# A change to a kernel

A Trainium2 kernel in Tile. Each change is traced through the code before it is run; then its result is given, and at the end why.

## The inputs

From the reference program:

~~~python
D_MODEL = 1024
BATCH = 1
SEQ = 1024
DEPTH = 1
MEM_LEN = 256
HG_HEADS = 4
HG_DK = 128
HG_DV = 128
HG_WIDTH = HG_HEADS * HG_DV
HG_CHUNK = 64
SG_GROUPS = 4
SG_DIM = 128
SG_WIDTH = SG_GROUPS * SG_DIM
SG_CHUNK = 128
MIX_WIDTH = HG_WIDTH + SG_WIDTH
IN_WIDTH = 4 * HG_WIDTH + 2 * SG_WIDTH
X_HEADS = 4
X_HEAD_DIM = D_MODEL // X_HEADS
D_FF = 2816
ALPHA = (2.0 * DEPTH) ** 0.25
BETA = (8.0 * DEPTH) ** -0.25
LN_EPS = 1e-5
kernel_name = "hybrid_hgrn2_sgu_macaron_deepnorm"
_drawn_inputs = setup_inputs
def setup_inputs(seed: int = 0) -> dict:
    key = jax.random.key(seed)
    ks = iter(jax.random.split(key, 48))
    L = DEPTH
    def nrm(shape, scale):
        return jax.random.normal(next(ks), shape, jnp.float32) * scale
    def gain(shape):
        return 1.0 + nrm(shape, 0.05)
    def bias(shape):
        return nrm(shape, 0.01)
    d_in = D_MODEL ** -0.5
    f_in = D_FF ** -0.5
    return {
        "x": nrm((BATCH, SEQ, D_MODEL), 1.0),
        "mem": nrm((BATCH, MEM_LEN, D_MODEL), 1.0),
        "ffn1_w_gate": nrm((L, D_MODEL, D_FF), d_in),
        "ffn1_w_up": nrm((L, D_MODEL, D_FF), d_in),
        "ffn1_w_down": nrm((L, D_FF, D_MODEL), f_in * BETA),
        "ln1_g": gain((L, D_MODEL)),
        "ln1_b": bias((L, D_MODEL)),
        "w_in": nrm((L, D_MODEL, IN_WIDTH), d_in),
        "hg_lb_logits": nrm((DEPTH + 1, HG_HEADS, HG_DK), 0.5),
        "hg_norm_g": gain((L, HG_DV)),
        "sg_ln_g": gain((L, SG_GROUPS, SG_DIM)),
        "sg_ln_b": bias((L, SG_GROUPS, SG_DIM)),
        "sg_w_s": nrm((L, SG_GROUPS, SG_CHUNK, SG_CHUNK), SG_CHUNK ** -0.5),
        "sg_b_s": gain((L, SG_GROUPS, SG_CHUNK)),
        "w_out": nrm((L, MIX_WIDTH, D_MODEL), (MIX_WIDTH ** -0.5) * BETA),
        "ln2_g": gain((L, D_MODEL)),
        "ln2_b": bias((L, D_MODEL)),
        "mem_ln_g": gain((L, D_MODEL)),
        "mem_ln_b": bias((L, D_MODEL)),
        "xa_w_q": nrm((L, D_MODEL, D_MODEL), d_in),
        "xa_w_k": nrm((L, D_MODEL, D_MODEL), d_in),
        "xa_w_v": nrm((L, D_MODEL, D_MODEL), d_in * BETA),
        "xa_w_o": nrm((L, D_MODEL, D_MODEL), d_in * BETA),
        "ln3_g": gain((L, D_MODEL)),
        "ln3_b": bias((L, D_MODEL)),
        "ffn2_w_gate": nrm((L, D_MODEL, D_FF), d_in),
        "ffn2_w_up": nrm((L, D_MODEL, D_FF), d_in),
        "ffn2_w_down": nrm((L, D_FF, D_MODEL), f_in * BETA),
        "ln4_g": gain((L, D_MODEL)),
        "ln4_b": bias((L, D_MODEL)),
    }
def setup_inputs(seed=0):
    import zlib
    import numpy as np
    out = dict(_drawn_inputs(seed))
    spreads = {}
    factors = {'ln1_b': 4.805,
     'hg_norm_g': 5.016,
     'sg_ln_g': 7.085,
     'sg_ln_b': 30.206,
     'sg_b_s': 5.238,
     'ln2_b': 5.637,
     'mem_ln_g': 8.0,
     'mem_ln_b': 41.0,
     'ln3_b': 5.657,
     'ln4_b': 5.86}
    for name, (base, spread) in spreads.items():
        noise = np.random.default_rng([zlib.crc32(name.encode()), seed]).standard_normal(out[name].shape)
        drawn = base * np.exp(spread * noise) if base else spread * noise
        out[name] = __import__('jax').numpy.asarray(drawn.astype(out[name].dtype))
    for name, factor in factors.items():
        out[name] = (out[name] * factor).astype(out[name].dtype)
    return out
~~~

## The kernel

This version passes the check below. Parts that the changes do not touch are left out, as marked.

~~~python
from contextlib import ExitStack
from functools import partial
import concourse.bass as bass
import concourse.tile as tile
from concourse import mybir
from concourse._compat import with_exitstack
F32 = mybir.dt.float32
F32R = mybir.dt.float32r
I32 = mybir.dt.int32
AF = mybir.ActivationFunctionType
ALU = mybir.AluOpType
AX = mybir.AxisListType
P = 128
D = 1024
T = 1024
KT = D // P
NT = T // P
HALF = T // 2
DFF = 2816
NF = DFF // P
MEM = 256
H = 4
CH = 128
ALPHA = 2.0 ** 0.25
EPS = 1e-5
LEVELS = [64, 32, 16, 8, 4, 2, 1]
@with_exitstack
def hybrid_layer_kernel(ctx: ExitStack, tc: tile.TileContext, a, out):
    nc = tc.nc
    PSUM = bass.MemoryType.PSUM
    const = ctx.enter_context(tc.tile_pool(name="const", bufs=1))
    xpool = ctx.enter_context(tc.tile_pool(name="xpool", bufs=1))
    wpool = ctx.enter_context(tc.tile_pool(name="wpool", bufs=5))
    gpool = ctx.enter_context(tc.tile_pool(name="gpool", bufs=22))
    small = ctx.enter_context(tc.tile_pool(name="small", bufs=8))
    psum = ctx.enter_context(tc.tile_pool(name="psum", bufs=1, space=PSUM))
    dram = ctx.enter_context(tc.tile_pool(name="dram", bufs=1, space=bass.MemoryType.DRAM))
    def gt(name, shape=(P, 1024), dtype=F32):
        return gpool.tile(list(shape), dtype, tag="g", name=name)
    def sm(name, shape):
        n = 1
        for d in shape[1:]:
            n *= d
        flat = small.tile([P, 24], F32, tag="sm", name=name)[:, 0:n]
        if len(shape) == 3:
            return flat.rearrange("p (i j) -> p i j", i=shape[1])
        return flat
    def ps_mm(name):
        return psum.tile([P, 512], F32, tag="mm", bufs=8, name=name)
    ps_tr = ps_mm
    flows = []
    def spawn(flow):
        if next(flow, StopIteration) is not StopIteration:
            flows.append(flow)
    def tick():
        flows[:] = [f for f in flows if next(f, StopIteration) is not StopIteration]
    def drain():
        while flows:
            tick()
    ident = const.tile([P, P], F32, name="ident")
    nc.gpsimd.memset(ident, 0.0)
    nc.gpsimd.affine_select(out=ident, in_=ident, compare_op=ALU.not_equal, fill=1.0,
                            base=0, pattern=[[-1, P]], channel_multiplier=1)
    mhalf = const.tile([P, 16], F32, name="mhalf")
    nc.gpsimd.memset(mhalf, -0.5)
    xh = [xpool.tile([P, KT, HALF], F32R, name=f"xh{i}") for i in range(2)]
    xl = [xpool.tile([P, KT, HALF], F32R, name=f"xl{i}") for i in range(2)]
    lops = dram.tile([7, NF // 2, P, HALF], F32, name="lops")
    rops = dram.tile([2, NF // 2, P, HALF], F32, name="rops")
    res = [dram.tile([T, D], F32, name=f"res{i}") for i in range(3)]
    def split(src, hi, lo):
        nc.scalar.activation(hi, src, AF.Copy)
        nc.vector.tensor_tensor(lo, src, hi.bitcast(F32), op=ALU.subtract)
    def load_raw(view, name):
        raw = wpool.tile([P] + list(view.shape[1:]), F32, tag="raw", bufs=3, name=f"{name}_r")
        nc.sync.dma_start(raw, view)
        return raw
    def split_w(raw, name):
        hi = wpool.tile(list(raw.shape), F32R, tag="whi", bufs=6, name=f"{name}_h")
        lo = wpool.tile(list(raw.shape), F32R, tag="wlo", bufs=5, name=f"{name}_l")
        split(raw, hi, lo)
        return hi, lo
    def load_split(view, name):
        return split_w(load_raw(view, name), name)
    def mm3(ps, lh, ll, rh, rl, first, last):
        nc.tensor.matmul(ps, lh, rh, start=first, stop=False)
        nc.tensor.matmul(ps, lh, rl, start=False, stop=False)
        nc.tensor.matmul(ps, ll, rh, start=False, stop=last)
    def wcol(w, c):
        return w[:, c * P:(c + 1) * P].rearrange("(kt p) c -> p kt c", p=P)
    def feat_part(ps, wt, half, t0, n):
        wh, wl = wt
        for k in range(KT):
            mm3(ps[:, t0:t0 + n], wh[:, k, :], wl[:, k, :], xh[half][:, k, t0:t0 + n],
                xl[half][:, k, t0:t0 + n], k == 0, k == KT - 1)
    def feat_group(wt, half, name):
        ps = ps_mm(name)
        feat_part(ps, wt, half, 0, HALF)
        return ps
    def to_xT(h_tile, tt, ks, name, keep=None):
        half, c0 = tt // 4, (tt % 4) * P
        for j in range(0, len(ks), 4):
            pt = ps_tr(f"pt_{name}_{j}")
            for q in range(4):
                nc.tensor.transpose(pt[:, q * P:(q + 1) * P],
                                    h_tile[:, (j + q) * P:(j + q + 1) * P], ident)
            k0 = ks[j]
            ptv = pt.rearrange("p (q t) -> p q t", q=4)
            split(ptv, xh[half][:, k0:k0 + 4, c0:c0 + P], xl[half][:, k0:k0 + 4, c0:c0 + P])
            if keep is not None:
                for i in range(2):
                    key = (k0 // 4, half, i)
                    if key not in keep:
                        keep[key] = gt(f"xf{k0 // 4}{half}{i}_{name}", (P, 2, HALF))
                    nc.scalar.activation(keep[key][:, :, c0:c0 + P], ptv[:, 2 * i:2 * i + 2, :], AF.Copy)
    def rsqrt_eps(dst, src, n, name, scale=None):
        ve = sm(f"ve_{name}", [P, n])
        if scale is None:
            nc.gpsimd.tensor_scalar(ve, src, EPS, None, op0=ALU.add)
        else:
            nc.gpsimd.tensor_scalar(ve, src, scale, EPS, op0=ALU.mult, op1=ALU.add)
        nc.gpsimd.tensor_tensor(dst, ve, mhalf[:, 0:n], op=ALU.pow)
    def load_bc(g, b, name):
        gb = gt(f"g_{name}")
        bb = gt(f"b_{name}")
        nc.sync.dma_start(gb, g.partition_broadcast(P))
        nc.sync.dma_start(bb, b.partition_broadcast(P))
        return gb, bb
    def layer_norm(y, gb, bb, name):
        stt = sm(f"st_{name}", [P, 2, 6])
        for j in range(2):
            nc.vector.bn_stats(stt[:, j, :], y[:, j * 512:(j + 1) * 512])
        mv = sm(f"mv_{name}", [P, 2])
        nc.vector.bn_aggr(mv, stt)
        rs = sm(f"rs_{name}", [P, 1])
        rsqrt_eps(rs, mv[:, 1:2], 1, name)
        nc.vector.scalar_tensor_tensor(y, y, mv[:, 0:1], gb, op0=ALU.subtract, op1=ALU.mult)
        nc.vector.scalar_tensor_tensor(y, y, rs[:, 0:1], bb, op0=ALU.mult, op1=ALU.add)
    def residual_norm(tt, lag, y, res_src, gb, bb, dst, make_xT, name, keep=None):
        r = gt(f"r_{name}")
        nc.sync.dma_start(r, res_src[tt * P:(tt + 1) * P, :])
        if isinstance(y, list):
            for dh in range(2):
                sl = slice(dh * 512, (dh + 1) * 512)
                nc.vector.scalar_tensor_tensor(r[:, sl], r[:, sl], ALPHA, y[dh], op0=ALU.mult, op1=ALU.add)
        else:
            nc.vector.scalar_tensor_tensor(r, r, ALPHA, y, op0=ALU.mult, op1=ALU.add)
        layer_norm(r, gb, bb, name)
        nc.sync.dma_start(dst[tt * P:(tt + 1) * P, :], r)
        if make_xT:
            for _ in range(lag):
                yield
            to_xT(r, tt, list(range(KT)), name, keep)
        yield
    def down_group(w, nk, grp, operand, res_src, gb, bb, dst, make_xT, name, keep=None):
        acc = {tt: [ps_mm(f"acc_{name}_{tt}_{dh}") for dh in range(2)] for tt in grp}
        for k in range(nk):
            wh, wl = load_split(w[k * P:(k + 1) * P, :], f"wd_{name}_{grp[0]}_{k}")
            ops = operand(grp, k)
            for tt in grp:
                oh, ol = ops[tt]
                for dh in range(2):
                    sl = slice(dh * 512, (dh + 1) * 512)
                    mm3(acc[tt][dh], oh, ol, wh[:, sl], wl[:, sl], k == 0, k == nk - 1)
            yield
        for i, tt in enumerate(grp):
            spawn(residual_norm(tt, 2 + i, acc[tt], res_src, gb, bb, dst, make_xT, f"{name}_{tt}", keep))
    def run(flow):
        for _ in flow:
            tick()
    def xT_operand(grp, k):
        return {tt: (xh[tt // 4][:, k, (tt % 4) * P:(tt % 4 + 1) * P],
                     xl[tt // 4][:, k, (tt % 4) * P:(tt % 4 + 1) * P]) for tt in grp}
    def half_sl(hf):
        return slice(hf * HALF, (hf + 1) * HALF)
    def x_combos(xf, name):
        tc_ = {p: [] for p in (4, 5, 6, 7)}
        for j in range(2):
# ... lines 179 to 183 left out
            for p, t in ((6, b22), (5, b11), (7, b12), (4, b21)):
                hi = gt(f"xc{p}h_{name}_{j}", (P, 2, HALF), F32R)
                lo = gt(f"xc{p}l_{name}_{j}", (P, 2, HALF), F32R)
                split(t, hi, lo)
                tc_[p].append((hi, lo))
        def rhs(p, k):
            if p in tc_:
                hi, lo = tc_[p][k // 2]
                return hi[:, k % 2, :], lo[:, k % 2, :]
            hf, kb = {1: (0, 0), 2: (0, 1), 3: (1, 1)}[p]
            return xh[hf][:, kb * 4 + k, :], xl[hf][:, kb * 4 + k, :]
        return rhs
    def w_combos(w, f1, f2, name):
# ... lines 197 to 204 left out
        s4 = wpool.tile([P, KT, P], F32R, tag="whi", bufs=6, name=f"{name}_4")
# ... lines 206 to 211 left out
    def strassen(wc, rhs, name):
# ... lines 213 to 215 left out
        def product(p):
            ps = ps_mm(f"st_{name}_{p}")
            wh, wl = wc[p]
            for k in range(4):
                rh, rl = rhs(p, k)
                mm3(ps, wh[:, k, :], wl[:, k, :], rh, rl, k == 0, k == 3)
            tick()
            return ps
        nc.scalar.activation(b0, product(1), AF.Copy)
        nc.vector.tensor_tensor(t0, b0, product(2), op=ALU.add)
        nc.scalar.activation(t1, product(3), AF.Copy)
        yield top, bot
        nc.scalar.activation(b1, product(5), AF.Copy)
        nc.vector.tensor_tensor(t1, t1, b1, op=ALU.add)
# ... lines 230 to 233 left out
        nc.vector.tensor_tensor(b0, b0, product(4), op=ALU.subtract)
        yield
    def ffn(wg, wu, wd, g, b, res_src, dst, make_xT, xf, name, fetch=None, between=(), before=None):
        wts = {}
        hts = {}
        def weights(f, i):
            if (f, i) not in wts:
                wts[f, i] = load_split(wcol((wg, wu)[i], f), f"w{'gu'[i]}_{name}_{f}")
            return wts[f, i]
        for f, hf in ((0, 0), (1, 0), (0, 1), (1, 1)):
            if (f, hf) == (0, 1):
                drain()
                if before is not None:
                    before()
            if hf == 0:
                hts[f] = gt(f"hb_{name}_{f}", (P, T))
            ps = [None, None]
            parts = 1 if fetch is None or f or hf else 2
            for part in range(parts):
                if fetch is not None and f == 0:
                    fetch(hf, part)
                for i in range(2):
                    if part == 0:
                        ps[i] = ps_mm(f"p{'gu'[i]}_{name}_{f}_{hf}")
                    feat_part(ps[i], weights(f, i), hf, part * HALF // parts, HALF // parts)
                    tick()
            s = hts[f][:, half_sl(hf)]
            nc.scalar.activation(s, ps[0], AF.Silu)
            nc.vector.scalar_tensor_tensor(s, ps[1], 0.5, s, op0=ALU.mult, op1=ALU.mult)
        store_h(0, [hts[i].rearrange("p (h t) -> p h t", h=2) for i in range(2)],
                [gt(f"hs_{name}_{i}", (P, 2, HALF)) for i in range(2)])
        rhs = None
        for i, stage in enumerate(between):
            if i == len(between) - 1:
                rhs = x_combos(xf, name)
            stage()
        rhs = rhs or x_combos(xf, name)
        for f in range(2, NF, 2):
            g2 = strassen(w_combos(wg, f, f + 1, f"wg_{name}_{f}"), rhs, f"g{name}_{f}")
            gts = next(g2)
            if f > 2:
                next(g2)
            u2 = strassen(w_combos(wu, f, f + 1, f"wu_{name}_{f}"), rhs, f"u{name}_{f}")
            uts = next(u2)
            if f == 2:
                next(g2)
            for t in gts:
                nc.scalar.activation(t, t, AF.Silu)
            next(u2)
            for i in range(2):
                nc.vector.scalar_tensor_tensor(gts[i], uts[i], 0.5, gts[i], op0=ALU.mult, op1=ALU.mult)
            store_h(f // 2, gts, uts)
        gb, bb = load_bc(g, b, name)
        down(wd, res_src, gb, bb, dst, make_xT, name)
    SLOT = {1: 0, 5: 1, 6: 2, 2: 3, 4: 4, 7: 5, 3: 6}
    def store_h(kp, h, tmp):
        a11, a21, a12, a22 = h[0][:, 0], h[0][:, 1], h[1][:, 0], h[1][:, 1]
        nc.vector.tensor_tensor(tmp[0][:, 0], a21, a22, op=ALU.add)
        nc.vector.tensor_tensor(tmp[0][:, 1], tmp[0][:, 0], a11, op=ALU.subtract)
        nc.vector.tensor_tensor(tmp[1][:, 0], a11, a21, op=ALU.subtract)
        nc.vector.tensor_tensor(tmp[1][:, 1], a12, tmp[0][:, 1], op=ALU.subtract)
        nc.sync.dma_start(lops[1:3, kp].rearrange("s p t -> p s t"), tmp[0])
        nc.sync.dma_start(lops[5:7, kp].rearrange("s p t -> p s t"), tmp[1])
        nc.sync.dma_start(lops[3:5, kp].rearrange("s p t -> p s t"), h[1])
        nc.sync.dma_start(lops[0, kp], a11)
    def down(wd, res_src, gb, bb, dst, make_xT, name):
# ... lines 300 to 303 left out
        def right(ps, k):
# ... lines 305 to 317 left out
            elif ps == (3, 7):
                r = wpool.tile([P, 2, HALF], F32, tag="raw", bufs=3, name=f"{n}_r")
                for i in range(2):
                    nc.sync.dma_start(r[:, i], wv[1 - i, k][:, HALF:])
                nc.vector.tensor_tensor(r[:, 1], r[:, 0], r[:, 1], op=ALU.subtract)
            else:
                r = load_raw(rops[1, k:min(k + 2, nk)].rearrange("k p d -> p k d"), n)
            return split_w(r, n)
        def left(ps, k):
            s0 = min(SLOT[p] for p in ps)
            src = lops[s0:s0 + 2, k] if len(ps) == 2 else lops[s0, k:min(k + 2, nk)]
            shape = (P, src.shape[0], HALF)
            raw, hi, lo = (gt(f"a{i}_{name}_{ps[0]}_{k}", shape, dt)
                           for i, dt in (("r", F32), ("h", F32R), ("l", F32R)))
            nc.sync.dma_start(raw, src.rearrange("s p t -> p s t"))
            split(raw, hi, lo)
            return hi, lo
        def products(*ps):
            banks = {p: [ps_mm(f"dp_{name}_{p}_{t}") for t in range(4)] for p in ps}
            for k in range(nk):
                i = k % 2 if len(ps) == 1 else 0
                if i == 0:
                    rh, rl = right(ps, k)
                    lh, ll = left(ps, k)
                for j, p in enumerate(ps):
                    r = i if len(ps) == 1 else j
                    l = i if len(ps) == 1 else SLOT[p] - min(SLOT[q] for q in ps)
                    for t in range(4):
                        ts = slice(t * P, (t + 1) * P)
                        mm3(banks[p][t], lh[:, l, ts], ll[:, l, ts], rh[:, r, :], rl[:, r, :],
                            k == 0, k == nk - 1)
                if len(ps) == 2 or i == 1:
                    tick()
            return [banks[p] for p in ps]
        def finish(half, tiles):
            for t in range(4):
                tt = half * 4 + t
                spawn(residual_norm(tt, 2 + t, tiles[t].rearrange("p h d -> p (h d)"), res_src, gb, bb,
                                    dst, make_xT, f"{name}_{tt}"))
        p1, p5 = products(1, 5)
        for t in range(4):
            nc.scalar.activation(top[t][:, 0], p1[t], AF.Copy)
        for t in range(4):
            nc.scalar.activation(bot[t][:, 1], p5[t], AF.Copy)
# ... lines 362 to 379 left out
    kv_dram = [dram.tile([2, P, 1024], F32, name=f"kv{i}") for i in range(2)]
    mT = {}
    def mem_norm():
        gb, bb = load_bc(a["mem_ln_g"][0], a["mem_ln_b"][0], "mem")
        mT["h"] = [gt(f"mTh{j}", (P, 4, MEM), F32R) for j in range(2)]
        mT["l"] = [gt(f"mTl{j}", (P, 4, MEM), F32R) for j in range(2)]
        ms = []
        for mt in range(2):
            m = gt(f"mem{mt}")
            nc.sync.dma_start(m, a["mem"][0, mt * P:(mt + 1) * P, :])
            layer_norm(m, gb, bb, f"mem{mt}")
            ms.append(m)
        yield
        yield
        for mt, m in enumerate(ms):
            for j in range(2):
                pt = ps_tr(f"ptm{mt}_{j}")
                for q in range(4):
                    nc.tensor.transpose(pt[:, q * P:(q + 1) * P],
                                        m[:, (j * 4 + q) * P:(j * 4 + q + 1) * P], ident)
                split(pt.rearrange("p (q t) -> p q t", q=4), mT["h"][j][:, :, mt * P:(mt + 1) * P],
                      mT["l"][j][:, :, mt * P:(mt + 1) * P])
    def mem_keys():
        for c in range(KT):
            wh, wl = load_split(wcol(a["xa_w_k"][0], c), f"wk{c}")
            ps = ps_mm(f"psk{c}")
            for k in range(KT):
                mm3(ps[:, :MEM], wh[:, k, :], wl[:, k, :], mT["h"][k // 4][:, k % 4, :],
                    mT["l"][k // 4][:, k % 4, :], k == 0, k == KT - 1)
            if c % 4 == 0:
                kt = gt(f"k{c}", (P, 4, MEM))
            nc.scalar.activation(kt[:, c % 4, :], ps[:, :MEM], AF.Copy)
            if c % 4 == 3:
                nc.sync.dma_start(kv_dram[0][c // 4], kt.rearrange("p c m -> p (c m)"))
            tick()
    def mem_values():
        acc = [[ps_mm(f"psv{m}_{dh}") for dh in range(2)] for m in range(2)]
        for k in range(KT):
            wh, wl = load_split(a["xa_w_v"][0, k * P:(k + 1) * P, :], f"wv{k}")
            for m in range(2):
                for dh in range(2):
                    sl = slice(dh * 512, (dh + 1) * 512)
                    ms = slice(m * P, (m + 1) * P)
                    mm3(acc[m][dh], mT["h"][k // 4][:, k % 4, ms], mT["l"][k // 4][:, k % 4, ms],
                        wh[:, sl], wl[:, sl], k == 0, k == KT - 1)
            tick()
        for m in range(2):
            v = gt(f"v{m}")
            for dh in range(2):
                nc.scalar.activation(v[:, dh * 512:(dh + 1) * 512], acc[m][dh], AF.Copy)
            nc.sync.dma_start(kv_dram[1][m], v)
    x = a["x"][0]
    xf1, xf2 = {}, {}
    xts = {}
    def load_x(tts):
        for tt in tts:
            xts[tt] = gt(f"x_{tt}")
            nc.sync.dma_start(xts[tt], x[tt * P:(tt + 1) * P, :])
    def fetch_x(hf, part):
        if hf == 1:
            return
        if part == 0:
            load_x((0, 1))
        else:
            load_x((2, 3, 4, 5, 6, 7))
            for tt in range(4, NT):
                spawn(late_x(xts[tt], tt))
        for tt in (0, 1) if part == 0 else (2, 3):
            to_xT(xts[tt], tt, list(range(KT)), f"x{tt}", xf1)
    def late_x(xt, tt):
        for _ in range(tt - 3):
            yield
        to_xT(xt, tt, list(range(KT)), f"x{tt}", xf1)
    def start_mem():
        spawn(mem_norm())
    ffn(a["ffn1_w_gate"][0], a["ffn1_w_up"][0], a["ffn1_w_down"][0],
        a["ln1_g"][0], a["ln1_b"][0], x, res[0], True, xf1, "f1", fetch_x,
        (mem_keys, mem_values), before=start_mem)
    lbt = const.tile([P, H], F32, name="lbt")
    oml = const.tile([P, H], F32, name="oml")
# ... lines 460 to 474 left out
    lbc = const.tile([P, H], F32, name="lbc")
    nc.vector.tensor_scalar(lbc, lbt, 2.0 ** -60, None, op0=ALU.max)
    lmask = const.tile([P, len(LEVELS), 64], F32, name="lmask")
    nc.gpsimd.memset(lmask, 1.0)
    for li, B in enumerate(LEVELS):
        m = lmask[:, li, :].rearrange("p (n r) -> p n r", r=B)
        n = 64 // B
# ... lines 482 to 485 left out
    wsT = const.tile([P, H, P], F32, name="wsT")
# ... lines 487 to 494 left out
    ones = const.tile([P, P], F32, name="ones")
    nc.gpsimd.memset(ones, 1.0)
    sgc = const.tile([P, 2, H], F32, name="sgc")
# ... lines 498 to 503 left out
    sbias = const.tile([P, H, P], F32, name="sbias")
# ... lines 505 to 507 left out
    ngb = const.tile([P, P], F32, name="ngb")
    nc.sync.dma_start(ngb, a["hg_norm_g"][0].partition_broadcast(P))
    w_in = a["w_in"][0]
    state = const.tile([P, H, P], F32, name="state")
    NC2 = NT // 2
    def blk(t, B):
        return t.rearrange("p (n two b) -> p n two b", two=2, b=B)
    def token_units(half, c0, name, evac):
        wts = []
        def unit(i):
            if not wts:
                wts.extend(load_split(w_in[2 * j * P:(2 * j + 2) * P, c0:c0 + 512]
                                      .rearrange("(k p) c -> p k c", p=P), f"{name}{half}{j}")
                           for j in range(KT // 2))
            ps = ps_mm(f"ps_{name}{half}_{i}")
            c = i * P
            for k in range(KT):
                wh, wl = wts[k // 2]
                mm3(ps, xh[half][:, k, c:c + P], xl[half][:, k, c:c + P], wh[:, k % 2, :],
                    wl[:, k % 2, :], k == 0, k == KT - 1)
            evac(i, ps)
        return [partial(unit, i) for i in range(NC2)]
    def feat_unit(half, c, name, evac):
        evac(feat_group(load_split(wcol(w_in, c), f"{name}{half}"), half, f"ps_{name}{half}"))
    class Mixers:
        def __init__(self, half):
            self.half = half
            self.v, self.o, self.u = {}, {}, {}
            self.kq, self.bs = {}, {}
        def pair(self, d, i, n):
            if i // 2 not in d:
                d[i // 2] = gt(f"{n}{self.half}{i // 2}", (P, 2, 512))
            return d[i // 2][:, i % 2, :]
        def evac_iv(self, i, ps):
            nc.scalar.activation(self.pair(self.v, i, "vt"), ps, AF.Copy)
        def evac_f(self, h, ps):
            self.kq[h] = gt(f"kq{self.half}{h}", (P, 2, HALF))
            self.bs[h] = gt(f"bs{self.half}{h}", (P, 2, HALF))
            nc.scalar.activation(self.bs[h][:, 1, :], ps, AF.Sigmoid)
            nc.scalar.activation(self.kq[h][:, 0, :], ps, AF.Sigmoid, scale=-1.0)
        def evac_q(self, h, ps):
            nc.scalar.activation(self.kq[h][:, 1, :], ps, AF.Copy)
        def evac_u(self, g, ps):
            nc.scalar.activation(self.pair(self.u, g, "ut"), ps, AF.Gelu_apprx_tanh)
        def evac_v(self, i, ps):
            spawn(self.spatial_gate(i, ps))
        def evac_g(self, i, ps):
            spawn(self.gate(i, ps))
        def spatial_gate(self, i, ps):
            n = f"{self.half}{i}"
# ... lines 558 to 565 left out
            rs = sm(f"sgrs{n}", [P, 4])
            rsqrt_eps(rs, mv[:, :, 1], 4, f"sg{n}")
            for g in range(4):
                sl = slice(g * P, (g + 1) * P)
                nc.vector.tensor_scalar(va[:, sl], va[:, sl], mv[:, g, 0:1], rs[:, g:g + 1],
                                        op0=ALU.subtract, op1=ALU.mult)
            yield
            yield
            pg = ps_tr(f"psg{n}")
            for g in range(4):
                sl = slice(g * P, (g + 1) * P)
                nc.tensor.matmul(pg[:, sl], va[:, sl], wsT[:, g, :], start=True, stop=True)
            for g in range(4):
                sl = slice(g * P, (g + 1) * P)
                nc.vector.scalar_tensor_tensor(va[:, sl], pg[:, sl], sgc[:, 0, g:g + 1], sbias[:, g, :],
                                               op0=ALU.mult, op1=ALU.add)
            for j in range(2):
                u = self.u[j][:, :, i * P:(i + 1) * P]
                nc.vector.tensor_tensor(u, va[:, j * 256:(j + 1) * 256].rearrange("p (g t) -> p g t", g=2),
                                        u, op=ALU.mult)
        def gate(self, i, ps):
            s = gt(f"sg{self.half}{i}", (P, 512))
            nc.scalar.activation(s, ps, AF.Silu)
            o = self.o[i // 2][:, i % 2, :]
            nc.vector.tensor_tensor(o, o, s, op=ALU.mult)
            yield
            to_xT(o, self.half * NC2 + i, [0, 1, 2, 3], f"oa{self.half}{i}")
            if i == NC2 - 1:
                for j in range(2):
                    ks = slice(4 + 2 * j, 6 + 2 * j)
                    split(self.u[j], xh[self.half][:, ks, :], xl[self.half][:, ks, :])
        def recurrence(self, h):
# ... lines 598 to 600 left out
            nc.scalar.activation(s_h, s_h, AF.Ln, bias=lbc[:, h:h + 1], scale=oml[:, h:h + 1])
            nc.vector.tensor_scalar(kk, kk, oml[:, h:h + 1], None, op0=ALU.mult)
            for c in range(NC2):
                cs = slice(c * CH, (c + 1) * CH)
                nc.vector.tensor_tensor_scan(b[:, cs], ones, s_h[:, cs], 0.0, op0=ALU.mult, op1=ALU.add)
            nc.gpsimd.memset(s_h, 0.0)
            b3 = b.rearrange("p (c t) -> p c t", t=CH)
            yield
            def prep(j):
                e2 = gt(f"e{n}_{j}", (P, 2, HALF))
                for i in range(2):
                    e = e2[:, i, :]
                    if 2 * j + i == len(LEVELS):
                        nc.vector.tensor_tensor(e.rearrange("p (c t) -> p c t", t=CH),
                                                b3[:, :, CH - 1:CH].broadcast_to([P, NC2, CH]), b3,
                                                op=ALU.subtract)
                        continue
                    B = LEVELS[2 * j + i]
                    bv, ev, nb = blk(b, B), blk(e, B), HALF // (2 * B)
                    ref = bv[:, :, 0, B - 1:B].broadcast_to([P, nb, B])
                    nc.vector.tensor_tensor(ev[:, :, 1, :], bv[:, :, 1, :], ref, op=ALU.subtract)
                    if B > 1:
                        nc.vector.tensor_tensor(ev[:, :, 0, :], ref, bv[:, :, 0, :], op=ALU.subtract)
                    else:
                        nc.vector.memset(ev[:, :, 0, :], 0.0)
                nc.scalar.activation(e2, e2, AF.Exp)
                for i in range(2):
                    e = e2[:, i, :]
                    if 2 * j + i == len(LEVELS):
                        nc.vector.tensor_tensor(e, kk, e, op=ALU.mult)
                        continue
                    ev, kv, qv = (blk(t, LEVELS[2 * j + i]) for t in (e, kk, q))
                    nc.vector.tensor_tensor(ev[:, :, 1, :], qv[:, :, 1, :], ev[:, :, 1, :], op=ALU.mult)
                    nc.vector.tensor_tensor(ev[:, :, 0, :], kv[:, :, 0, :], ev[:, :, 0, :], op=ALU.mult)
                return e2
            def score(j, e2):
                psl = ps_mm(f"psl{n}_{j}")
                for i in range(2):
                    li = 2 * j + i
                    if li == len(LEVELS):
                        continue
                    B = LEVELS[li]
                    m = P - B if B >= 16 else P
                    for c in range(NC2):
                        e = e2[:, i, c * CH:(c + 1) * CH]
                        nc.tensor.matmul(psl[:m, (i * NC2 + c) * 64:(i * NC2 + c + 1) * 64]
                                         .rearrange("p (n b) -> p n b", b=B),
                                         e[:, :m], blk(e, B)[:, :, 1, :], start=True, stop=True)
                    nc.vector.copy_predicated(
                        blk(s_h, B)[:m, :, 1, :].rearrange("p (c n) b -> p c n b", c=NC2),
                        lmask[:m, li, :].bitcast(I32).rearrange("p (n b) -> p n b", b=B)
                            .unsqueeze(1).broadcast_to([m, NC2, 64 // B, B]),
                        psl[:m, i * 256:(i + 1) * 256].rearrange("p (c n b) -> p c n b", c=NC2, b=B))
            e0 = prep(0)
            yield
            e1 = prep(1)
            yield
            score(0, e0)
            e2 = prep(2)
            yield
            score(1, e1)
            e3 = prep(3)
            yield
            score(2, e2)
            ebe = sm(f"ebe{n}", [P, NC2])
            nc.scalar.activation(b, b, AF.Exp)
            nc.vector.tensor_copy(ebe.unsqueeze(2), b3[:, :, CH - 1:CH])
            psd = ps_mm(f"psd{n}")
            for c in range(NC2):
                cs = slice(c * CH, (c + 1) * CH)
                nc.tensor.matmul(psd[:, cs], kk[:, cs], q[:, cs], start=True, stop=True)
            nc.vector.tensor_tensor(b, q, b, op=ALU.mult)
            nc.vector.copy_predicated(
                s_h.rearrange("p (c t) -> p c t", c=NC2),
                ident.bitcast(I32).unsqueeze(1).broadcast_to([P, NC2, CH]),
                psd.rearrange("p (c t) -> p c t", c=NC2))
            yield
            score(3, e3)
            ks = gt(f"ks{n}", (P, 2, HALF))
            pt = ps_tr(f"ptk{n}")
            for c in range(NC2):
                cs = slice(c * CH, (c + 1) * CH)
                nc.tensor.transpose(pt[:, cs], e3[:, 1, cs], ident)
            nc.scalar.activation(ks[:, 0, :], pt, AF.Copy)
            yield
            pk = ps_mm(f"pkv{n}")
            for c in range(NC2):
                cs = slice(c * CH, (c + 1) * CH)
                nc.tensor.matmul(pk[:, cs], ks[:, 0, cs], self.v[c // 2][:, c % 2, h * P:(h + 1) * P],
                                 start=True, stop=True)
            before = state[:, h, :] if self.half else None
            if self.half:
                nc.vector.tensor_copy(ks[:, 1, 0:CH], before)
            for c in range(NC2):
                if c == NC2 - 1 and self.half:
                    break
                dst = state[:, h, :] if c == NC2 - 1 else ks[:, 1, (c + 1) * CH:(c + 2) * CH]
                src = pk[:, c * CH:(c + 1) * CH]
                if before is None:
                    nc.vector.tensor_copy(dst, src)
                else:
                    nc.vector.scalar_tensor_tensor(dst, before, ebe[:, c:c + 1], src,
                                                   op0=ALU.mult, op1=ALU.add)
                before = dst
            yield
            po = ps_mm(f"po{n}")
            for c in range(NC2):
                cs = slice(c * CH, (c + 1) * CH)
                first = c == 0 and not self.half
                if not first:
                    nc.tensor.matmul(po[:, cs], b[:, cs], ks[:, 1, cs], start=True, stop=False)
                nc.tensor.matmul(po[:, cs], s_h[:, cs], self.v[c // 2][:, c % 2, h * P:(h + 1) * P],
                                 start=first, stop=True)
            ss = sm(f"ss{n}", [P, NC2])
            for c in range(NC2):
                nc.scalar.activation(ks[:, 0, c * P:(c + 1) * P], po[:, c * P:(c + 1) * P], AF.Square,
                                     accum_out=ss[:, c:c + 1])
            rs = sm(f"hrs{n}", [P, NC2])
            rsqrt_eps(rs, ss, NC2, f"hg{n}", scale=1.0 / P)
            for c in range(NC2):
                nc.vector.scalar_tensor_tensor(self.pair(self.o, c, "ot")[:, h * P:(h + 1) * P],
                                               po[:, c * P:(c + 1) * P], rs[:, c:c + 1], ngb,
                                               op0=ALU.mult, op1=ALU.mult)
        def head(self):
            return token_units(self.half, 1024, "wiv", self.evac_iv) + self.gates(0)
        def gates(self, h):
            return [partial(feat_unit, self.half, 4 + h, f"wf{h}", partial(self.evac_f, h)),
                    partial(feat_unit, self.half, h, f"wq{h}", partial(self.evac_q, h))]
        def us(self, g):
            return [partial(feat_unit, self.half, 16 + g, f"wu{g}", partial(self.evac_u, g))]
        def body(self):
            start = [[partial(spawn_late, self.recurrence, h)] for h in range(H)]
            vs = token_units(self.half, 2560, "wvs", self.evac_v)
            return (start[0] + self.gates(1) + self.us(0) + self.us(1) + start[1] + self.gates(2)
                    + self.us(2) + self.us(3) + start[2] + self.gates(3) + vs[:2] + start[3] + vs[2:])
        def tail(self):
            return token_units(self.half, 1536, "wg", self.evac_g)
    def spawn_late(flow, h):
        spawn(flow(h))
    def play(units):
        for unit in units:
            unit()
            if not (isinstance(unit, partial) and unit.func is spawn_late):
                tick()
    m0, m1 = Mixers(0), Mixers(1)
    play(m0.head())
    play(m0.body())
    play(m1.head())
    play(m0.tail())
    play(m1.body())
    gb, bb = load_bc(a["ln2_g"][0], a["ln2_b"][0], "mx")
    def mix_group(grp):
        return down_group(a["w_out"][0], KT, grp, xT_operand, res[0], gb, bb, res[1], True, "mx")
    run(mix_group((0, 1)))
    play(m1.tail())
# ... lines 756 to 760 left out
    def q_proj(half, c):
        wt = load_split(wcol(a["xa_w_q"][0], c), f"waq{half}_{c}")
        ps = feat_group(wt, half, f"paq{half}_{c}")
        if c % 2 == 0:
            qs[half, c // 2] = (gt(f"aqh{half}_{c}", (P, 2, HALF), F32R),
                                gt(f"aql{half}_{c}", (P, 2, HALF), F32R))
        hi, lo = (t[:, c % 2, :] for t in qs[half, c // 2])
        nc.scalar.activation(hi, ps, AF.Copy, scale=1.0 / 16.0)
        nc.vector.scalar_tensor_tensor(lo, ps, 1.0 / 16.0, hi.bitcast(F32),
                                       op0=ALU.mult, op1=ALU.subtract)
    def scores(half, h):
        qh, ql = qs[half, h]
        for tp in range(2):
            ps = ps_mm(f"pss{half}_{h}_{tp}")
            for i in range(2):
                ts = slice((tp * 2 + i) * P, (tp * 2 + i + 1) * P)
                o = ps[:, i * MEM:(i + 1) * MEM]
                for j in range(2):
                    c = h * 2 + j
                    mm3(o, qh[:, j, ts], ql[:, j, ts], kTh[c // 4][:, c % 4, :],
                        kTl[c // 4][:, c % 4, :], j == 0, j == 1)
            nmx = sm(f"nmx{half}_{h}_{tp}", [P, 2])
            psv = ps.rearrange("p (i m) -> p i m", i=2)
            nc.vector.tensor_reduce(nmx, psv, axis=AX.X, op=ALU.max, negate=True)
            pr = gt(f"pr{half}_{h}_{tp}", (P, 512))
            sums = sm(f"sums{half}_{h}_{tp}", [P, 2])
            for i in range(2):
                nc.scalar.activation(pr[:, i * MEM:(i + 1) * MEM], psv[:, i, :], AF.Exp,
                                     bias=nmx[:, i:i + 1], accum_out=sums[:, i:i + 1])
            nc.vector.reciprocal(sums, sums)
            for i in range(2):
                nc.vector.tensor_scalar(pr[:, i * MEM:(i + 1) * MEM], pr[:, i * MEM:(i + 1) * MEM],
                                        sums[:, i:i + 1], None, op0=ALU.mult)
            prs[half, h, tp] = pr
    pts = {}
    def probs_T(half, h):
        pTh = gt(f"pTh{half}_{h}", (P, 2, HALF), F32R)
        pTl = gt(f"pTl{half}_{h}", (P, 2, HALF), F32R)
        for tp in range(2):
            pr = prs[half, h, tp]
            pt = ps_tr(f"ptp{half}_{h}_{tp}")
            for m in range(2):
                for i in range(2):
# ... lines 804 to 808 left out
    def attend(half, h):
        pTh, pTl = pts[half, h]
        for j in range(2):
            c = h * 2 + j
            cs = slice(c * P, (c + 1) * P)
            ps = ps_mm(f"pao{half}_{c}")
            for m in range(2):
                mm3(ps, vmh[m][:, cs], vml[m][:, cs], pTh[:, m, :], pTl[:, m, :], m == 0, m == 1)
            split(ps, xh[half][:, c, :], xl[half][:, c, :])
    kTh, kTl = ([gt(f"kT{t}{j}", (P, 4, MEM), F32R) for j in range(2)] for t in "hl")
    vmh, vml = ([gt(f"vm{t}{j}", dtype=F32R) for j in range(2)] for t in "hl")
    for j in range(2):
        for i, (hi, lo) in enumerate(((kTh[j].rearrange("p c m -> p (c m)"),
                                       kTl[j].rearrange("p c m -> p (c m)")), (vmh[j], vml[j]))):
            t = gt(f"kv{i}{j}")
            nc.sync.dma_start(t, kv_dram[i][j])
            split(t, hi, lo)
    for c in range(KT):
        q_proj(0, c)
        tick()
    drain()
    scores(0, 0)
    for h in range(H):
        q_proj(1, 2 * h)
        probs_T(0, h)
        if h < H - 1:
# ... lines 835 to 838 left out
        attend(0, h)
    gb, bb = load_bc(a["ln3_g"][0], a["ln3_b"][0], "xa")
    def out_group(grp):
        return down_group(a["xa_w_o"][0], KT, grp, xT_operand, res[1], gb, bb, res[2], True, "xa", xf2)
    first = out_group((0, 1))
    for h in range(H):
        next(first)
        probs_T(1, h)
        if h < H - 1:
            scores(1, h + 1)
        next(first)
        attend(1, h)
    run(first)
# ... lines 852 to 856 left out
_INS = ["x", "mem", "ffn1_w_gate", "ffn1_w_up", "ffn1_w_down", "ln1_g", "ln1_b", "w_in",
# ... lines 858 to 860 left out
def kernel(**inputs):
# ... lines 862 to 868 left out
    for name in _INS:
        arr = _np.ascontiguousarray(inputs[name])
        arrays[f"in_{name}_dram"] = arr
        args[name] = nc.dram_tensor(f"in_{name}_dram", arr.shape, _mybir.dt.from_np(arr.dtype),
                                    kind="ExternalInput").ap()
    out = nc.dram_tensor("out_0_dram", (1, T, D), F32, kind="ExternalOutput").ap()
# ... lines 875 to 879 left out
~~~

## The check

Each version is built for the chip and then run in the instruction-level simulator with its race detector on. The run must end, and the outputs must be finite and agree with the reference within bounds. A version can fail by a data race, a semaphore race, a deadlock, NaN or inf, wrong values, a read of memory that it has not written, or a refusal by the build. The simulator fills memory that was never written with NaN and refuses most reads of bytes that still belong to an earlier tile. Tile gives a tile its slot at its first write; tiles of one tag take their slots in the order in which the code first writes them, while other ready work may be reordered; a deadlock over slots is found when the kernel is built.

## Change 1, to the kernel above

~~~diff
--- before.py
+++ after.py
@@ -46,17 +46,26 @@
             return flat.rearrange("p (i j) -> p i j", i=shape[1])
         return flat
     def ps_mm(name):
-        return psum.tile([P, 512], F32, tag="mm", bufs=8, name=name)
-    ps_tr = ps_mm
+        return psum.tile([P, 512], F32, tag="mm", bufs=6, name=name)
+    def ps_tr(name):
+        return psum.tile([P, 512], F32, tag="tr", bufs=2, name=name)
     flows = []
     def spawn(flow):
-        if next(flow, StopIteration) is not StopIteration:
-            flows.append(flow)
-    def tick():
-        flows[:] = [f for f in flows if next(f, StopIteration) is not StopIteration]
+        wait = next(flow, None)
+        if wait is not None:
+            flows.append([flow, wait])
+    def tick(us):
+        for f in list(flows):
+            f[1] -= us
+            while f[1] <= 0:
+                wait = next(f[0], None)
+                if wait is None:
+                    flows.remove(f)
+                    break
+                f[1] += wait
     def drain():
         while flows:
-            tick()
+            tick(5.0)
     ident = const.tile([P, P], F32, name="ident")
     nc.gpsimd.memset(ident, 0.0)
     nc.gpsimd.affine_select(out=ident, in_=ident, compare_op=ALU.not_equal, fill=1.0,
@@ -148,10 +157,9 @@
         layer_norm(r, gb, bb, name)
         nc.sync.dma_start(dst[tt * P:(tt + 1) * P, :], r)
         if make_xT:
-            for _ in range(lag):
-                yield
+            yield lag
             to_xT(r, tt, list(range(KT)), name, keep)
-        yield
+        yield 0
     def down_group(w, nk, grp, operand, res_src, gb, bb, dst, make_xT, name, keep=None):
         acc = {tt: [ps_mm(f"acc_{name}_{tt}_{dh}") for dh in range(2)] for tt in grp}
         for k in range(nk):
@@ -162,12 +170,12 @@
                 for dh in range(2):
                     sl = slice(dh * 512, (dh + 1) * 512)
                     mm3(acc[tt][dh], oh, ol, wh[:, sl], wl[:, sl], k == 0, k == nk - 1)
-            yield
+            yield 1.3 * len(grp)
         for i, tt in enumerate(grp):
-            spawn(residual_norm(tt, 2 + i, acc[tt], res_src, gb, bb, dst, make_xT, f"{name}_{tt}", keep))
+            spawn(residual_norm(tt, 9 + 6 * i, acc[tt], res_src, gb, bb, dst, make_xT, f"{name}_{tt}", keep))
     def run(flow):
-        for _ in flow:
-            tick()
+        for us in flow:
+            tick(us)
     def xT_operand(grp, k):
         return {tt: (xh[tt // 4][:, k, (tt % 4) * P:(tt % 4 + 1) * P],
                      xl[tt // 4][:, k, (tt % 4) * P:(tt % 4 + 1) * P]) for tt in grp}
@@ -219,7 +227,7 @@
             for k in range(4):
                 rh, rl = rhs(p, k)
                 mm3(ps, wh[:, k, :], wl[:, k, :], rh, rl, k == 0, k == 3)
-            tick()
+            tick(2.6)
             return ps
         nc.scalar.activation(b0, product(1), AF.Copy)
         nc.vector.tensor_tensor(t0, b0, product(2), op=ALU.add)
@@ -256,7 +264,7 @@
                     if part == 0:
                         ps[i] = ps_mm(f"p{'gu'[i]}_{name}_{f}_{hf}")
                     feat_part(ps[i], weights(f, i), hf, part * HALF // parts, HALF // parts)
-                    tick()
+                    tick(5.2 / parts)
             s = hts[f][:, half_sl(hf)]
             nc.scalar.activation(s, ps[0], AF.Silu)
             nc.vector.scalar_tensor_tensor(s, ps[1], 0.5, s, op0=ALU.mult, op1=ALU.mult)
@@ -333,7 +341,8 @@
             split(raw, hi, lo)
             return hi, lo
         def products(*ps):
-            banks = {p: [ps_mm(f"dp_{name}_{p}_{t}") for t in range(4)] for p in ps}
+            banks = {p: [(ps_tr if j and t > 1 else ps_mm)(f"dp_{name}_{p}_{t}") for t in range(4)]
+                     for j, p in enumerate(ps)}
             for k in range(nk):
                 i = k % 2 if len(ps) == 1 else 0
                 if i == 0:
@@ -346,13 +355,12 @@
                         ts = slice(t * P, (t + 1) * P)
                         mm3(banks[p][t], lh[:, l, ts], ll[:, l, ts], rh[:, r, :], rl[:, r, :],
                             k == 0, k == nk - 1)
-                if len(ps) == 2 or i == 1:
-                    tick()
+                tick(2.6 * len(ps))
             return [banks[p] for p in ps]
         def finish(half, tiles):
             for t in range(4):
                 tt = half * 4 + t
-                spawn(residual_norm(tt, 2 + t, tiles[t].rearrange("p h d -> p (h d)"), res_src, gb, bb,
+                spawn(residual_norm(tt, 14 + 6 * t, tiles[t].rearrange("p h d -> p (h d)"), res_src, gb, bb,
                                     dst, make_xT, f"{name}_{tt}"))
         p1, p5 = products(1, 5)
         for t in range(4):
@@ -389,8 +397,7 @@
             nc.sync.dma_start(m, a["mem"][0, mt * P:(mt + 1) * P, :])
             layer_norm(m, gb, bb, f"mem{mt}")
             ms.append(m)
-        yield
-        yield
+        yield 15
         for mt, m in enumerate(ms):
             for j in range(2):
                 pt = ps_tr(f"ptm{mt}_{j}")
@@ -411,7 +418,7 @@
             nc.scalar.activation(kt[:, c % 4, :], ps[:, :MEM], AF.Copy)
             if c % 4 == 3:
                 nc.sync.dma_start(kv_dram[0][c // 4], kt.rearrange("p c m -> p (c m)"))
-            tick()
+            tick(2.6)
     def mem_values():
         acc = [[ps_mm(f"psv{m}_{dh}") for dh in range(2)] for m in range(2)]
         for k in range(KT):
@@ -422,7 +429,7 @@
                     ms = slice(m * P, (m + 1) * P)
                     mm3(acc[m][dh], mT["h"][k // 4][:, k % 4, ms], mT["l"][k // 4][:, k % 4, ms],
                         wh[:, sl], wl[:, sl], k == 0, k == KT - 1)
-            tick()
+            tick(2.6)
         for m in range(2):
             v = gt(f"v{m}")
             for dh in range(2):
@@ -447,8 +454,7 @@
         for tt in (0, 1) if part == 0 else (2, 3):
             to_xT(xts[tt], tt, list(range(KT)), f"x{tt}", xf1)
     def late_x(xt, tt):
-        for _ in range(tt - 3):
-            yield
+        yield 5.2 * (tt - 3)
         to_xT(xt, tt, list(range(KT)), f"x{tt}", xf1)
     def start_mem():
         spawn(mem_norm())
@@ -534,6 +540,7 @@
             self.half = half
             self.v, self.o, self.u = {}, {}, {}
             self.kq, self.bs = {}, {}
+            self.heads, self.gated = 0, 0
         def pair(self, d, i, n):
             if i // 2 not in d:
                 d[i // 2] = gt(f"{n}{self.half}{i // 2}", (P, 2, 512))
@@ -569,8 +576,7 @@
                 sl = slice(g * P, (g + 1) * P)
                 nc.vector.tensor_scalar(va[:, sl], va[:, sl], mv[:, g, 0:1], rs[:, g:g + 1],
                                         op0=ALU.subtract, op1=ALU.mult)
-            yield
-            yield
+            yield 11
             pg = ps_tr(f"psg{n}")
             for g in range(4):
                 sl = slice(g * P, (g + 1) * P)
@@ -583,12 +589,17 @@
                 u = self.u[j][:, :, i * P:(i + 1) * P]
                 nc.vector.tensor_tensor(u, va[:, j * 256:(j + 1) * 256].rearrange("p (g t) -> p g t", g=2),
                                         u, op=ALU.mult)
+            self.gated += 1
         def gate(self, i, ps):
             s = gt(f"sg{self.half}{i}", (P, 512))
             nc.scalar.activation(s, ps, AF.Silu)
+            while self.heads < H:
+                yield 2.6
             o = self.o[i // 2][:, i % 2, :]
             nc.vector.tensor_tensor(o, o, s, op=ALU.mult)
-            yield
+            yield 10
+            while self.gated < NC2:
+                yield 2.6
             to_xT(o, self.half * NC2 + i, [0, 1, 2, 3], f"oa{self.half}{i}")
             if i == NC2 - 1:
                 for j in range(2):
@@ -605,7 +616,7 @@
                 nc.vector.tensor_tensor_scan(b[:, cs], ones, s_h[:, cs], 0.0, op0=ALU.mult, op1=ALU.add)
             nc.gpsimd.memset(s_h, 0.0)
             b3 = b.rearrange("p (c t) -> p c t", t=CH)
-            yield
+            yield 5.2
             def prep(j):
                 e2 = gt(f"e{n}_{j}", (P, 2, HALF))
                 for i in range(2):
@@ -652,15 +663,15 @@
                             .unsqueeze(1).broadcast_to([m, NC2, 64 // B, B]),
                         psl[:m, i * 256:(i + 1) * 256].rearrange("p (c n b) -> p c n b", c=NC2, b=B))
             e0 = prep(0)
-            yield
+            yield 5.2
             e1 = prep(1)
-            yield
+            yield 5.2
             score(0, e0)
             e2 = prep(2)
-            yield
+            yield 5.2
             score(1, e1)
             e3 = prep(3)
-            yield
+            yield 5.2
             score(2, e2)
             ebe = sm(f"ebe{n}", [P, NC2])
             nc.scalar.activation(b, b, AF.Exp)
@@ -674,7 +685,7 @@
                 s_h.rearrange("p (c t) -> p c t", c=NC2),
                 ident.bitcast(I32).unsqueeze(1).broadcast_to([P, NC2, CH]),
                 psd.rearrange("p (c t) -> p c t", c=NC2))
-            yield
+            yield 5.2
             score(3, e3)
             ks = gt(f"ks{n}", (P, 2, HALF))
             pt = ps_tr(f"ptk{n}")
@@ -682,7 +693,7 @@
                 cs = slice(c * CH, (c + 1) * CH)
                 nc.tensor.transpose(pt[:, cs], e3[:, 1, cs], ident)
             nc.scalar.activation(ks[:, 0, :], pt, AF.Copy)
-            yield
+            yield 5.2
             pk = ps_mm(f"pkv{n}")
             for c in range(NC2):
                 cs = slice(c * CH, (c + 1) * CH)
@@ -702,7 +713,7 @@
                     nc.vector.scalar_tensor_tensor(dst, before, ebe[:, c:c + 1], src,
                                                    op0=ALU.mult, op1=ALU.add)
                 before = dst
-            yield
+            yield 5.2
             po = ps_mm(f"po{n}")
             for c in range(NC2):
                 cs = slice(c * CH, (c + 1) * CH)
@@ -721,6 +732,7 @@
                 nc.vector.scalar_tensor_tensor(self.pair(self.o, c, "ot")[:, h * P:(h + 1) * P],
                                                po[:, c * P:(c + 1) * P], rs[:, c:c + 1], ngb,
                                                op0=ALU.mult, op1=ALU.mult)
+            self.heads += 1
         def head(self):
             return token_units(self.half, 1024, "wiv", self.evac_iv) + self.gates(0)
         def gates(self, h):
@@ -741,7 +753,7 @@
         for unit in units:
             unit()
             if not (isinstance(unit, partial) and unit.func is spawn_late):
-                tick()
+                tick(5.2)
     m0, m1 = Mixers(0), Mixers(1)
     play(m0.head())
     play(m0.body())
@@ -825,7 +837,7 @@
             split(t, hi, lo)
     for c in range(KT):
         q_proj(0, c)
-        tick()
+        tick(5.2)
     drain()
     scores(0, 0)
     for h in range(H):
~~~

### Trace

1. Hunks in order.
 - `ps_mm`: tag "mm" drops from 8 to 6 slots; `ps_tr` becomes its own tag "tr" with 2.
 - `spawn`/`tick`/`drain`: flows carry a time credit; `tick(us)` spends it.
 - `residual_norm`, `down_group`, `run`: lags become 9 + 6i; a group step is worth 1.3·len(grp).
 - `strassen`, `ffn`, `products`, `finish`: timed ticks; banks 2 and 3 of a second product go to "tr".
 - `mem_norm`, `mem_keys`, `mem_values`, `late_x`: timed waits.
 - `Mixers`: counters `heads` and `gated`; `gate` polls both; `spatial_gate` and `recurrence` yield microseconds.
 - `play` and the `q_proj` loop: `tick(5.2)`.

2. PSUM total. A [P, 512] fp32 tile is 2048 bytes, one bank. 6 + 2 = 8 banks, exactly what the Trainium skill gives per partition. The total is unchanged.

3. Does any yield left bare look like an end? `spawn` and `tick` treat None as finished. `recurrence` has eight printed yields, after the scan, e0, e1, score 0, score 1, psd, ks and pk; all eight become `yield 5.2`. `residual_norm` has `yield lag` and `yield 0`, `mem_norm` 15, `late_x` one number, `gate` numbers, `spatial_gate` 11. The bare yields in `strassen` are driven by `next(g2)`/`next(u2)`, never spawned. `yield 0` makes the loop call `next` again, which returns None and removes the flow. No flow is lost on the printed lines.

4. Can `tick` or `drain` spin for ever? A poll adds 2.6 each time, so one tick does finitely many. In `drain` a gate polls until `self.heads` reaches 4; the recurrences sit in the same list and advance too, each ending in `self.heads += 1`. The list is copied and iterated safely while removing.

5. `products` with pairs: p1 takes four "mm"; p5 takes t = 0, 1 from "mm" and t = 2, 3 from "tr". That is 6 and 2, exactly full. Could a flow ticked inside the k loop ask for a bank? Before the first down, flows come from `late_x` (drained at (0, 1)) and `mem_norm`. The latter waits 15: two ticks of 5.2 in (0, 1) and one in (1, 1) make 15.6, so it ends before `mem_keys`. During a pair product the list is therefore empty, unless hidden lines of `down` call `finish` early. The one-operand case takes four "mm" only, k = 0 to 10, each with one 2.6 tick.

6. `finish` and the following reads of xh. The old code also left transposes lagged by 2 + t ticks, while `m0.head()` unit 0 reads xh[0] before any tick. Whatever completes them lies in left-out lines of `down` or beyond. By `store_h`, product 6 uses a21 + a22 − a11; in the Winograd form both output halves need it, so an early `finish` before product 6 is not suggested. A `drain` there also works with timed lags. This cannot be settled further from print.

7. First FFN. Part 0: two ticks of 2.6 with no flow. Part 1 spawns tt = 4..7 with 5.2, 10.4, 15.6, 20.8. Two ticks of 2.6 release tt 4; (1, 0) adds 10.4 and releases 5 and, depending on rounding, 6; `drain()` before (0, 1) finishes the rest. Half 1 is read only after that.

8. `mem_values` holds four "mm" banks, no flow competing. `down_group` holds four for a pair of tiles, leaving two for psl, psd, pk and po, each of which is evacuated in its own segment; transposes use "tr". Nothing in those evacuations waits for the group. Does the open group block a later "mm" first write? It only holds four slots, and its own matmuls need no new bank. The next group's four wait for residual reads already traced. `ps_tr` tiles in `to_xT` come one after another, each freed by its `split` and the optional copies.

9. First mixer. Head 3 is spawned before `vs[2:]`: two ticks, then six in `m1.head()`, giving 8 × 5.2 = its 8 waits. Each decrement reaches exactly zero, so `heads` is 4 when `m0.tail()` begins. The last spatial gate waits 11 and finishes on the third tick. Gate i multiplies o at spawn and transposes after two ticks (10.4 ≥ 10). It overwrites only columns of tile i, which only unit i of the tail reads. Gate 3 writes u across all columns of blocks 4..7, after every tail unit, at the first ticked unit of `m1.body()`, which reads xh[1].

10. Second mixer. Does the slower group clock leave head 3 unfinished at `m1.tail()`? Two ticks of 5.2 and eight of 2.6 give 31.2 against 41.6, so yes: unlike the old code, it is late. Gate 0 would then read o too early, but `while self.heads < H:` holds it, and `o = self.o[i // 2]` is taken after the loop. Two, or with rounding three, tail ticks finish head 3, which precedes the gates in the list. Spatial gates have passed 11 by then, and `while self.gated < NC2:` guards u.

11. Do transposes reach xh[1] before w_out reads it? Gate 3 is spawned with head 3 finished and waits 10: its own 5.2 and two group steps of 2.6 give 10.4. A group on tiles 2, 3 between (lines 756 to 760 left out) supplies 20.8. Residuals 9 and 15 of a group finish within the next 20.8, and in the `q_proj` loop they take two and three ticks, as before; `drain()` follows before `scores`.

12. "g" slots with s now held. At the start of `m1.tail()`: v 2, o 2, u 2, gb/bb 2, head 3's bs and ks 2, two r, and then at most four s: at most 16 of 22. The s write waits for no missing consumer of its own: head 3 needs no further "g" tile after ks, since `pair(self.o...)` already exists from earlier heads.

13. `ps` in `evac_g` is consumed by the Silu before the first poll, so gates hold no bank while waiting. Cross attention: the open group has four "mm", scores and attend use the other two, `probs_T` uses "tr". The deciding lines of `probs_T` are left out.

14. Engine rules: no new operand type appears; the "tr" bank accumulates like any other bank, with start at k == 0. New waits on tiles are made by Tile from the trace order.

15. Forecast. No printed line yields a fault. The riskiest new access is gate's read of o in the second half before head 3 is done, closed by `while self.heads < H:`; next is the full 6 + 2 occupancy in pair products, closed by the empty flow list there. The remaining doubt lies in hidden lines: the end of `down`, and group sizes at 756 to 760.

Verdict before the run: it passes the check (chance of passing: 85 in 100).

### Result

The version passed the check.

## Why change 1 passed

A near version read memory that it had not written, or went out of bounds:

~~~text
RuntimeError: Attempt to read data for sbuf tensor ot10_7698 (id: 889) accessed memory that's potentially conflicting with
  - ut00_5913 (line 39, id: 714)
~~~

From that version to this one:

~~~diff
--- before.py
+++ after.py
@@ -541,4 +541,5 @@
             self.v, self.o, self.u = {}, {}, {}
             self.kq, self.bs = {}, {}
+            self.heads, self.gated = 0, 0
         def pair(self, d, i, n):
             if i // 2 not in d:
@@ -589,10 +590,15 @@
                 nc.vector.tensor_tensor(u, va[:, j * 256:(j + 1) * 256].rearrange("p (g t) -> p g t", g=2),
                                         u, op=ALU.mult)
+            self.gated += 1
         def gate(self, i, ps):
             s = gt(f"sg{self.half}{i}", (P, 512))
             nc.scalar.activation(s, ps, AF.Silu)
+            while self.heads < H:
+                yield 2.6
             o = self.o[i // 2][:, i % 2, :]
             nc.vector.tensor_tensor(o, o, s, op=ALU.mult)
             yield 10
+            while self.gated < NC2:
+                yield 2.6
             to_xT(o, self.half * NC2 + i, [0, 1, 2, 3], f"oa{self.half}{i}")
             if i == NC2 - 1:
@@ -727,4 +733,5 @@
                                                po[:, c * P:(c + 1) * P], rs[:, c:c + 1], ngb,
                                                op0=ALU.mult, op1=ALU.mult)
+            self.heads += 1
         def head(self):
             return token_units(self.half, 1024, "wiv", self.evac_iv) + self.gates(0)
~~~

The place most easily broken is the second half's `gate`, which reads `o` across the columns of all four heads. Under the timed scheduler, head 3 of `m1` has eight waits of 5.2, 41.6 in all. Before `m1.tail()` it receives two ticks of 5.2 and eight of 2.6 from `run(mix_group((0, 1)))`, 31.2 in all. Its last segment, which writes its 128 columns through `self.pair(self.o, c, "ot")`, has therefore not been emitted.

The near version lacks `while self.heads < H:`, so gate 0 of the second half multiplies `o` as soon as it is spawned. Its message names that tile: the read of `ot10_7698` met bytes still belonging to `ut00_5913`. The earlier heads had already given `ot10` its slot; the columns left unwritten are head 3's.

Here `self.heads += 1` ends each recurrence and the gate polls until four are done. The old tick-per-step scheduler gave head 3 ten ticks for eight yields, so it was finished in time.

The rule comes from the message and the stated check: the simulator refuses most reads of bytes that still belong to an earlier tile. Tile orders accesses as the code issues them, so a read issued before its write cannot be mended by it.

On a chip. No chip run of this version is shown, and a pass in the simulator leaves that open.

The trace in hindsight. Step 10 decided it: 31.2 against 41.6, with the gate held by `while self.heads < H:`. The near version's message confirms that risk, naming `ot10`, the tile gate 0 reads first. 

Step 6 (the end of `down`), the group sizes at "756 to 760" in step 11, and `probs_T` in step 13 rested on left-out lines; step 6's placing of `finish` is a guess from the Winograd form. The pass settles that none of these breaks the check, but not where the hidden drains stand. The `gated` guard is not isolated by any run: by step 10's count the spatial gates have already passed their wait of 11.

To carry over. When flows change from counting ticks to spending time, add up each producer's waits against the ticks given before its consumer is issued; where they fall short, look for an explicit completion guard before the read.
